# A change to a kernel

A Trainium2 kernel in raw Bass. Each change is traced through the code before it is run; then its result is given, and at the end why.

## The inputs

From the reference program:

~~~python
D_MODEL = 1024
BATCH = 1
SEQ = 512
DEPTH = 2
MEM_LEN = 256
D_FF = 2816
CONV_CH = 256
CONV_W = 31
SC_CH = 256
SC_W = 3
N_HEADS = 8
HEAD_DIM = 64
ATT_W = N_HEADS * HEAD_DIM
IDX_HEADS = 4
IDX_DIM = 64
TOPK_MAX = 256
Q_BLOCK = 128
ROPE_THETA = 10000.0
XA_HEADS = 4
XA_DIM = D_MODEL // XA_HEADS
MIX_W = CONV_CH + SC_CH + ATT_W
SPLIT_SIZES = (CONV_CH, CONV_CH,
               SC_CH, SC_CH, SC_CH,
               ATT_W, ATT_W, ATT_W,
               IDX_HEADS * IDX_DIM, IDX_DIM, IDX_HEADS)
N_IN = sum(SPLIT_SIZES)
SPLIT_POINTS = tuple(int(v) for v in np.cumsum(SPLIT_SIZES)[:-1])
IDX_SCALE = (IDX_HEADS ** -0.5) * (IDX_DIM ** -0.5)
RET_HEADS = 4
RET_QK_DIM = 64
RET_V_DIM = 128
RET_CHUNK = 128
DIFF_HEADS = 4
DIFF_HEAD_DIM = 64
DIFF_V_DIM = 2 * DIFF_HEAD_DIM
FFN_HIDDEN = ((int(math.ceil(8 * D_MODEL / 3)) + 255) // 256) * 256
NORM_EPS = 1e-6
RET_Q_W = RET_HEADS * RET_QK_DIM
RET_V_W = RET_HEADS * RET_V_DIM
DIFF_V_W = DIFF_HEADS * DIFF_V_DIM
def setup_inputs(seed=0):
    out = dict(first_inputs(seed))
    for name, value in second_inputs(seed + 1).items():
        if name != "x":
            out[name + "_2"] = value
    return out
def setup_inputs(seed=0):
    import zlib
    import numpy as np
    out = dict(_drawn_inputs(seed))
    spreads = {}
    factors = {'ffn1_norm': 3.291,
     'conf_ln_g': 4.903,
     'conf_ln_b': 4.841,
     'xa_norm': 8.0,
     'mem_norm': 8.0,
     'ffn2_norm': 5.337,
     'final_norm': 3.314,
     'ret_norm_2': 17.005,
     'diff_norm_2': 12.894,
     'ffn_norm_2': 2.979,
     'final_norm_2': 8.119}
    for name, (base, spread) in spreads.items():
        noise = np.random.default_rng([zlib.crc32(name.encode()), seed]).standard_normal(out[name].shape)
        drawn = base * np.exp(spread * noise) if base else spread * noise
        out[name] = __import__('jax').numpy.asarray(drawn.astype(out[name].dtype))
    for name, factor in factors.items():
        out[name] = (out[name] * factor).astype(out[name].dtype)
    return out
~~~

## The kernel

This version passes the check below. Parts that the changes do not touch are left out, as marked.

~~~python
import math
from contextlib import ExitStack, contextmanager, nullcontext
import numpy as np
import concourse.bass as bass
from concourse import mybir
F32 = mybir.dt.float32
F32R = mybir.dt.float32r
I32 = mybir.dt.int32
ACT = mybir.ActivationFunctionType
ALU = mybir.AluOpType
AX_X = mybir.AxisListType.X
P = 128
S = 512
D = 1024
F = 2816
KT = D // P
NQ = S // P
# ... lines 18 to 36 left out
C_ID, C_ONE, C_ROT, C_DIST, C_NEG, C_DEC, C_BIG, C_INV = 0, 128, 256, 384, 896, 1408, 1920, 2048
# ... lines 38 to 101 left out
def constants():
# ... lines 103 to 109 left out
    c[:, C_DIST:C_DIST + S] = dist
    c[:, C_NEG:C_NEG + S] = np.where(dist >= 0, 0.0, -BIG)
    c[:, C_DEC:C_DEC + S] = np.where(m - p >= 0, m - p, 1e9)
    c[:, C_BIG:C_BIG + P] = np.where(np.arange(P)[None, :] <= p, 0.0, BIG)
    inv = (10000.0 ** (-np.arange(0, 64, 2) / 64)).astype(np.float32)
    c[:, C_INV] = inv[np.arange(P) % 32] * np.where(np.arange(P) % 64 < 32, 1.0, -1.0)
    c[:, C_ONE:C_ONE + P] = 1.0
    return c
class At:
    def __init__(self, base, i=0):
        self.base, self.i = base, i
        self.slot, self.no, self.turn = base % RING, base + 4 * i, base // RING + i
    def plus(self, c):
        return At(self.base + c, self.i)
def swapped(n, c):
    return c if (n - c % 2) % RING < 3 else c ^ 1
class Chain:
    def __init__(self, sem):
        self.sem, self.base, self.k = sem, 0, 0
    def done(self, eng, ins):
        ins.then_inc(self.sem, 1)
        self.k += 1
        eng.wait_ge(self.sem, self.base + self.k)
    @contextmanager
    def loop(self, eng, start, end, per):
        base, k = self.base, self.k
        with eng.Fori(start, end) as i:
            self.base = base + (i - start) * per
            yield i
            assert self.k == k + per, f"per should be {self.k - k}"
        self.base, self.k = base, k + per * (end - start)
def two_blocks(nc, A, out):
    ctx = ExitStack()
    with ctx:
        def sb(name, shape, dt=F32):
            return ctx.enter_context(nc.sbuf_tensor(name, shape, dt))
        def sem(name):
            return ctx.enter_context(nc.semaphore(name))
# ... lines 148 to 153 stand in the diff
        rstd = sb("rstd", [P, S])
        small = sb("small", [P, 128])
# ... lines 156 to 161 stand in the diff
        sums = sb("sums", [P, 8 * HC])
        with ExitStack() as operands:
            u_hi, u_lo, h_hi, h_lo = (
                operands.enter_context(nc.sbuf_tensor(n, [P, KT * S], F32R)) for n in ("u_hi", "u_lo", "h_hi", "h_lo"))
        spare = sb("spare", [P, 4 * KT * S])
        U_HI, U_LO, H_HI = 0, KT, 2 * KT
        bank = [ctx.enter_context(nc.psum_tensor(f"bank{i}", [P, S], F32)) for i in range(8)]
        def from_slot(n):
            return [bank[(n + i) % RING] for i in range(RING)] + bank[RING:]
        def two_slots(w, p, k):
            slots = slice(p.slot, p.slot + 2) if p.slot < 3 else slice(0, RING, 3)
            return w[:, slots, k * P:(k + 1) * P]
        def block_at(p, t, banks=None):
            o = banks[t // 2] if banks else bank[(p.slot + t // 2) % RING]
            return o[:, t % 2 * 2 * P:t % 2 * 2 * P + 2 * P]
        def view(at, n):
            return mem[:, at:at + n]
        def tile(t, k, n=1):
            if isinstance(k, int):
                return t[:, k * S:(k + n) * S]
            return t[:, bass.ds(k * S, n * S)]
        def col(k):
            return par[:, k:k + 1] if isinstance(k, int) else par[:, bass.ds(k, 1)]
# ... lines 185 to 194 stand in the diff
        conv = [view(15108, S), view(15620, S)]
        gate_t, tanh_t, up_t = view(0, S), view(S, S), view(2 * S, S)
        kept, part_2, part_3 = view(3 * S, S), view(4 * S, HS), view(4 * S + HS, HS)
        w_sum = view(10752, 4 * HC)
        u_half = sums.rearrange("p (k s n) -> p k s n", s=2, n=HS)
        t_sum = [u_half[:, 0:4, 0, :], u_half[:, 0:4, 1, :], u_half[:, 4:8, 1, :], u_half[:, 4:8, 0, :]]
        t_sign = [1.0, 1.0, -1.0, 1.0]
        pair_s = [[tile(spare, U_HI + 2 * b + i) for i in range(2)] for b in range(4)]
        early_s = [[spare[:, S * k + at:S * k + at + P * (i + 1)] for k, at in to]
                   for i, to in enumerate((((H_HI, 0), (H_HI, P)), ((H_HI + 1, 0), (H_HI + 1, 2 * P)), ((3 * KT, 0), (3 * KT + 1, 0))))]
        def pair_of(i):
            return early_s[i] if i < 3 else pair_s[i % 4]
        px = [tile(spare, U_HI + 4 + i)[:, 0:MEM] for i in range(4)]
        q_t, k_t, v_t = view(0, 2048), view(2048, 2048), view(4096, 2048)
        work = [view(6144 + WTILES[t], P * (t + 1)) for t in range(NQ)]
        pt = [[view(7424 + 1664 * i, 2048) for i in range(2)],
              [spare[:, U_LO * S + 1664 * i:U_LO * S + 1664 * i + 2048] for i in range(2)]]
        q_idx = [view(7424 + S * h, S) for h in range(2)]
        halves = q_idx
        idx_halves = [view(2048 + S * i, S) for i in range(C_AV)]
        a_pad = [view(9472 + (PAD + S) * i, PAD + S) for i in range(2)]
        k_idx = view(10556, S)
        tap_t = [tile(spare, H_HI + 6 + i) for i in (0, 1, KT, KT + 1)]
        rot_c, rot_s, rstd_2 = (tile(spare, H_HI + i) for i in (4, 5, KT + 4))
        relu_t = [view(8448 + S * i, S) for i in range(2)]
        c_pad = [view(11520 + (SC_PAD + S) * i, SC_PAD + S) for i in range(2)]
        b_gate = [view(12548 + S * i, S) for i in range(2)]
        yb_t = [view(10752, S), b_gate[0]]
        sc_t = tap_t[0]
        qx = view(0, 4096)
        km, vm = view(4096, 2048), view(6144, 2048)
        mem_in = view(8192, 2048)
        ptx = [view(10240 + 1024 * i, 1024) for i in range(2)]
        dq_t, dk_t, dv_t = view(0, 1024), view(1024, 1024), view(2048, 2048)
        rq_t, rk_t, rv_t = view(4096, 1024), view(5120, 1024), view(6144, 2048)
        d_pt = [view(8192 + P * (t * (t + 1) // 2), P * (t + 1)) for t in range(NQ)]
        d_s = [[view(9472 + P * (t * (t + 1) + j * (t + 1)), P * (t + 1)) for j in range(2)] for t in range(NQ)]
# ... lines 232 to 246 left out
        j_diag, j_scale = y_buf[0], conv[1]
# ... lines 248 to 250 left out
        var, inv = small[:, 24:28], small[:, 28:32]
# ... lines 252 to 261 left out
        j_var, j_inv = ln_var, ln_inv
# ... lines 263 to 280 left out
        stat_mm, stat_var, stat_inv, stat_diag, stat_bc, rstd_set = (
            sem(n) for n in ("stat_mm", "stat_var", "stat_inv", "stat_diag", "stat_bc", "rstd_set"))
# ... lines 283 to 315 left out
        block = ctx.enter_context(nc.Block())
        @block.sync
        def _(sp_e):
            def load(p, w, l, k0, kn, c, width=P):
                sp_e.wait_ge(split, p.no + 1)
                dst = raw[:, p.slot, 0:kn * P].rearrange("p (k n) -> p k n", n=P)[:, :, 0:width]
                cols = slice(c, c + width) if isinstance(c, int) else bass.ds(c, width)
# ... lines 323 to 337 left out
            def load_plain(n, l, name, chunks, first=0, values=False):
                with sp_e.Fori(0, chunks // 4) as i:
                    for j in range(4):
                        load(At(n + j, i), W[name], l, 0, KT, (i * 4 + (first + (swapped(n + j, j) if values else j))) * P)
            sp_e.dma_start(const[:, 0:2 * P], A["consts"][:, 0:2 * P]).then_inc(first_in, 16)
# ... lines 343 to 367 left out
            sp_e.dma_start(const[:, 2 * P:C_N], A["consts"][:, 2 * P:C_N]).then_inc(setup_in, 16)
            for l in range(2):
# ... lines 370 to 383 left out
                load_plain(n + O_KV + 8, l, "xa_wkv", 8, first=8, values=True)
# ... lines 385 to 394 left out
                sp_e.dma_start(out[0, t * P:(t + 1) * P, :], y_out[:, t * D:(t + 1) * D]).then_inc(stored, 16)
            sp_e.wait_ge(stored, 16 * NQ)
        @block.tensor
        def _(pe):
            mm = nc.tensor.matmul
            def chunk(p, rhs_hi, rhs_lo, kn=KT, last=None, n=S, ks=None, order=None, to=None, after=None):
                order = order or range(kn)
                ks = ks or order
                if ks[0] == order[0]:
                    pe.wait_ge(split, p.no + RING + 1)
                    if after is None:
                        pe.wait_ge(taken, p.no + 1)
                    elif after is not FREE:
                        pe.wait_ge(taken, after + RING + 1)
                s = p.slot
                for k in ks:
                    if last is not None and k >= kn - 2:
                        pe.wait_ge(last[0], last[1] - (kn - 1 - k))
                    w = slice(k * P, (k + 1) * P)
                    r = slice(k * n, (k + 1) * n)
                    o = (to or bank[s])[:, 0:n]
                    mm(o, w_hi[:, s, w], rhs_hi[:, r], start=k == order[0], stop=False)
                    mm(o, w_hi[:, s, w], rhs_lo[:, r], start=False, stop=False)
                    ins = mm(o, w_lo[:, s, w], rhs_hi[:, r], start=False, stop=k == order[-1])
                if ks[-1] == order[-1]:
                    ins.then_inc(tiles, 1)
            def stat(q):
                pe.wait_ge(sq_sum, 8 * q - (q == 12))
                if q == 12:
                    pe.wait_ge(last_squared, 1)
                for t in range(NQ):
                    ins = mm(bank[7][:, t:t + 1], sumsq[:, t * P:(t + 1) * P], one, start=True, stop=q < 12)
                    if q == 12:
                        ins = mm(bank[7][:, t:t + 1], last_square[:, t * P:(t + 1) * P], one, start=False, stop=True)
                if q == 8:
                    for t in range(NQ):
                        ins = mm(bank[7][:, NQ + t:NQ + t + 1], j_sum[:, t * P:(t + 1) * P], one, start=True, stop=True)
# ... lines 432 to 438 stand in the diff
                    pe.wait_ge(u_ready, 8 * q + 6)
                chunk(p, u_hi, u_lo, last=last if j == 0 else None)
                if j == 0 and q and q != 8:
                    stat(q)
                if j == 1 and q and q != 8:
                    spread(q)
            def product(o, w, rhs):
                for k in range(KT // 2):
                    (wh, wl), (rh, rl) = w(k), rhs(k)
                    mm(o, wh, rh, start=k == 0, stop=False)
                    mm(o, wh, rl, start=False, stop=False)
                    ins = mm(o, wl, rh, start=False, stop=k == KT // 2 - 1)
                return ins
            def fast_pair(p, m, fast):
                p1 = p.plus(1)
                m1, m5 = bank[p.slot][:, 0:HS], bank[p.slot][:, HS:S]
                m2, m3 = bank[p1.slot][:, 0:HS], bank[p1.slot][:, HS:S]
                m6, m7, m4 = (bank[RING + i][:, 0:HS] for i in range(3))
                def plain_w(slot, half):
                    return lambda k: tuple(w[:, slot, half * HC + k * P:half * HC + (k + 1) * P] for w in (w_hi, w_lo))
                def summed_w(j):
                    return lambda k: tuple(w[:, j * HC + k * P:j * HC + (k + 1) * P] for w in (sum_hi, sum_lo))
                def plain_u(half, tokens):
                    return lambda k: tuple(u[:, (4 * half + k) * S + tokens * HS:(4 * half + k) * S + (tokens + 1) * HS]
                                           for u in (u_hi, u_lo))
                def summed_u(j):
                    return lambda k: (t_hi[:, j, k, :], t_lo[:, j, k, :])
                pe.wait_ge(split, p.no + RING + 1)
                pe.wait_ge(taken, p1.no + 1)
                product(m1, plain_w(p.slot, 0), plain_u(0, 0))
                product(m2, plain_w(p.slot, 1), plain_u(1, 0)).then_inc(tiles, 1)
                pe.wait_ge(t_split, T_COUNT * (fast + 1))
                pe.wait_ge(s_split, m + 2)
                product(m5, summed_w(S1), summed_u(T1)).then_inc(w_mm, 1)
                product(m6, summed_w(S2), summed_u(T2)).then_inc(w_mm, 1)
                product(m3, summed_w(S4), plain_u(1, 1)).then_inc(w_mm, 1)
                product(m7, summed_w(S3), summed_u(T3)).then_inc(w_mm, 1)
                pe.wait_ge(split, p1.no + RING + 1)
                product(m4, plain_w(p1.slot, 1), summed_u(T4)).then_inc(tiles, 1)
            def result_transpose(k):
# ... lines 479 to 481 left out
                for t in range(NQ):
                    ins = nc.tensor.transpose(bank[4 + k % 2][:, t * P:(t + 1) * P], z_in[:, k * S + t * P:k * S + (t + 1) * P], ident)
                ins.then_inc(x_tr, 1)
            def ffn(n, q, f, end=False):
                for g, (f0, fn) in enumerate(F_GROUPS):
                    if g == 0:
# ... lines 488 to 491 left out
                        for j in range(0 if q else 1, 4):
# ... lines 493 to 495 left out
                            if not q and j == 1:
                                pe.wait_ge(x_set, KT)
                                pe.wait_ge(par_in_set, 16 * 15)
                                for t in range(3):
                                    ins = nc.tensor.transpose(bank[6][:, t * P:(t + 1) * P], par_in[:, t * P:(t + 1) * P], ident)
# ... lines 501 to 532 left out
            def transposes(e, src, blocks, to, width=P):
                for j in range(blocks):
                    ins = nc.tensor.transpose(bank[to][:, j * P:(j + 1) * P], src[:, j * P:(j + 1) * P], ident)
                ins.then_inc(e, 1)
            def values(p, hi, lo, blocks, outs, last, n=S, after=None):
# ... lines 538 to 543 left out
                for t, o in zip(blocks, outs):
                    for k in range(KT):
                        u = slice(k * n + t * P, k * n + (t + 1) * P)
                        mm(o, hi[:, u], two_slots(w_hi, p, k), start=k == 0, stop=False)
                        mm(o, hi[:, u], two_slots(w_lo, p, k), start=False, stop=False)
                        ins = mm(o, lo[:, u], two_slots(w_hi, p, k), start=False, stop=k == KT - 1)
# ... lines 550 to 553 left out
            def values_half(n, c, hi, lo, to=None, after=None):
                p, blocks = At(n - c % 2), (2, 3) if c % 2 else (0, 1)
                values(p, hi, lo, blocks, [block_at(p, t, to) for t in blocks], NQ - 1, after=after)
            pe.wait_ge(first_in, 32)
            nc.tensor.transpose(bank[3][:, 0:2 * KT], par_in[0:2 * KT, 0:P], const[0:2 * KT, C_ID:C_ID + 2 * KT]).then_inc(par_tr, 1)
            for t in range(NQ):
                pe.wait_ge(x_landed[t], 16)
                for k in range(KT - 1):
                    if t == 0 and X_BANK[k] == 3:
                        pe.wait_ge(par_set, 1)
                    ins = nc.tensor.transpose(bank[X_BANK[k]][:, t * P:(t + 1) * P], x_in[:, t * D + k * P:t * D + (k + 1) * P], ident)
# ... lines 565 to 568 left out
            for t in range(NQ):
                k = KT - 1
                ins = nc.tensor.transpose(bank[X_BANK[k]][:, t * P:(t + 1) * P], x_in[:, t * D + k * P:t * D + (k + 1) * P], ident)
            ins.then_inc(x_tr, 1)
            for l in range(2):
# ... lines 574 to 577 left out
                for c in range(C_V2):
# ... lines 579 to 585 left out
                    if p == 1:
                        pe.wait_ge(taken, n0 + RING + 1)
                        for t in range(NQ):
                            ins = nc.tensor.transpose(bank[7][:, 4 * t:4 * t + 4], y_buf[0][64:68, t * P:(t + 1) * P],
                                                      const[64:68, C_ID + 64:C_ID + 68])
# ... lines 591 to 594 left out
                    if 3 <= p < 6:
                        for i in range(4 * p - 12, 4 * p - 8):
                            t, h = 1 + i // 4, i % 4
                            rows = slice(64 * (h % 2), 64 * (h % 2) + 64)
                            if i >= 4:
                                pe.wait_ge(idx_relu, 12 * l + i - 3)
                            mm(bank[I_BANK[i % 4]][:, 0:P * (t + 1)], q_idx[h // 2][rows, t * P:(t + 1) * P],
                               k_idx[rows, 0:P * (t + 1)], start=True, stop=True).then_inc(idx_mm, 1)
                s0, t0 = SCORES1 * l, TRANS1 * l
                def pv_pair(c):
# ... lines 605 to 609 left out
                    for j in range(NQ):
                        for e in range(2):
                            at = j * S + 64 * (2 * c + e)
                            ins = mm(turned[2][64 * e:64 * e + 64, j * P:S], v_t[:, at:at + 64],
# ... lines 614 to 617 left out
                for i in range(16 + LAG + 2):
                    if i < 16:
# ... lines 620 to 626 left out
                        for e in range(2):
                            rows = slice(64 * e, 64 * e + 64)
                            ins = mm(turned[D_BANK[i % 2][e]][:, 0:P * (t + 1)], q_t[rows, c * S + t * P:c * S + (t + 1) * P],
# ... lines 630 to 641 left out
                    for t in LATE_BLOCKS.get(i, ()):
                        values(At(n0 + C_V2), u_hi, u_lo, (t,), [block_at(At(n0 + C_V2), t)], NQ - 1)
                    if n >= 5 and n % 4 == 1:
                        pv_pair(n // 4 - 1)
                    if i == 6:
                        pe.wait_ge(taken, n0 + N_IN1 + RING)
                        pe.wait_ge(tap_added, ADDED * (l + 1))
                        mm(turned[3][:, :], ones, conv[0], start=True, stop=False)
                        mm(turned[3][:, :], ones, conv[1], start=False, stop=True).then_inc(ln_mean, 1)
                    if i == 9:
                        pe.wait_ge(ln_sq, 2 * l + 2)
                        for t in range(NQ):
                            for c in range(2):
                                ins = mm(turned[3][:, t:t + 1], y_buf[c][:, t * P:(t + 1) * P], one, start=c == 0, stop=c == 1)
                        ins.then_inc(ln_mm, 1)
                    if i == 12:
                        pe.wait_ge(ln_d, l + 1)
                        mm(turned[3][:, :], ones, rope_t, start=True, stop=True).then_inc(ln_bc, 1)
# ... lines 660 to 682 left out
                for c in range(8):
# ... lines 684 to 687 left out
                    if 2 <= c < 6:
# ... lines 689 to 692 left out
                        for k in range(2):
                            for t in range(2):
                                ins = nc.tensor.transpose(bank[S_BANK[r % 2]][:, (2 * k + t) * P:(2 * k + t + 1) * P],
                                                          mem_in[:, t * D + (2 * r + k) * P:t * D + (2 * r + k + 1) * P], ident)
# ... lines 697 to 700 left out
                for g in range(4):
                    p = At(n0 + 2 * g)
                    values(p, h_hi, h_lo, (0, 1), [bank[p.slot][:, 0:MEM], bank[p.slot][:, MEM:2 * MEM]], 1, n=MEM)
                s0, t0 = SCORES1 * l + 16, TRANS1 * l + 32
                pe.wait_ge(taken, n0 + RING)
                for i in range(16 + LAG + 2):
                    if i < 16:
# ... lines 708 to 713 left out
                        for c in range(2):
                            ins = mm(turned[S_BANK[i % 3]][:, 0:MEM], qx[:, (2 * h + c) * S + t * P:(2 * h + c) * S + (t + 1) * P],
# ... lines 716 to 723 left out
                    if n >= 5 and n % 4 == 1:
                        h = n // 4 - 1
                        pe.wait_ge(t_set, t0 + 4 * h + 4)
                        for d in range(2):
                            if 2 * h + d >= 3:
                                pe.wait_ge(o_ready, PV1 * l + 4 + 2 * h + d - 2)
                            for j in range(2):
                                ins = mm(turned[(2 * h + d + 1) % 3][:, :], vm[:, j * D + (2 * h + d) * P:j * D + (2 * h + d + 1) * P],
# ... lines 732 to 735 left out
            for l in range(2):
# ... lines 737 to 750 left out
                def d_scores(i):
# ... lines 752 to 757 left out
                    for j in range(2):
                        rows = slice(64 * j, 64 * j + 64)
                        ins = mm(bank[4 + j][:, 0:P * (t + 1)], dq_t[rows, at + t * P:at + (t + 1) * P],
# ... lines 761 to 771 left out
                def d_values(i):
# ... lines 773 to 781 left out
                    for j in range(t + 1):
                        ins = mm(bank[7][:, t * P:(t + 1) * P], d_pt[t][:, j * P:(j + 1) * P],
# ... lines 784 to 789 left out
                def r_scores(r):
# ... lines 791 to 797 left out
                    for x_ in range(2):
                        rows = slice(64 * x_, 64 * x_ + 64)
                        ins = mm(r_bank[x_][:, 0:S - j * P], rk_t[rows, e * S + j * P:e * S + (j + 1) * P],
                                 rq_t[rows, e * S + j * P:(e + 1) * S], start=True, stop=True)
                    ins.then_inc(r_mm, 1)
                def r_values(h):
# ... lines 804 to 807 left out
                    for t in range(NQ):
                        for j in range(t + 1):
                            ins = mm(r_bank[x_][:, t * P:(t + 1) * P], sd[x_][j][:, (t - j) * P:(t - j + 1) * P],
# ... lines 811 to 818 left out
                for c in range(24):
# ... lines 820 to 833 left out
                    if l == 0 and c == 4:
                        pe.wait_ge(j_diag_set, 1)
                        pe.wait_ge(rstd_set, q + 1)
                        mm(bank[7][:, :], ones, j_diag, start=True, stop=True).then_inc(j_bc, 1)
# ... lines 838 to 879 left out
        def _(act):
# ... lines 881 to 889 left out
            def keep_rstd(q):
                act.wait_ge(stat_bc, q + 1)
# ... lines 892 to 1028 left out
            for l in range(2):
# ... lines 1030 to 1036 left out
                for c in range(C_V2 + 1):
# ... lines 1038 to 1049 left out
                    if 0 <= p < C_AV:
                        act.wait_ge(idx_sined, C_AV * l + p + 1)
                        for h in range(4 if p else 2):
                            at, to = 32 * h, 32 * (h ^ 1)
                            act.dma_start(idx_halves[p][to:to + 32, :], y_buf[p % 2][at:at + 32, :]).then_inc(idx_changed[p], 16)
                    if C_Q <= p < C_V:
# ... lines 1056 to 1060 left out
                        for h in range(4):
                            at, to = 32 * h, 32 * (h ^ 1)
                            act.dma_start(halves[p % 2][to:to + 32, :], y_buf[p % 2][at:at + 32, :]).then_inc(changed[p % 2], 16)
                    if c in (C_AG, C_AG + 1):
                        act.wait_ge(taken, n0 + c + RING + 1)
                        a(y_buf[c % 2], y_buf[c % 2], ACT.Tanh, scale=0.5).then_inc(a_tanh, 1)
# ... lines 1067 to 1081 left out
                    if C_V <= c < C_V2:
                        values_stored(2 * l, n0 + c, c - C_V, v_t, inv)
# ... lines 1084 to 1090 left out
                for i in range(16 + LAG + 3):
# ... lines 1092 to 1104 left out
                    if i in (15, 16):
# ... lines 1106 to 1110 left out
                        a(y_buf[c], conv[c], ACT.Tanh, scale=0.5).then_inc(ln_t, 1)
# ... lines 1112 to 1120 left out
                    if i in (2, 4):
                        c = C_V2 + i // 2 - 1
                        values_stored(2 * l, n0 + c, c - C_V, v_t, inv, more=False)
# ... lines 1124 to 1188 left out
            for l in range(2):
# ... lines 1190 to 1193 left out
                token_scale = inv if l else j_inv
                def decays(e):
                    if e:
                        act.wait_ge(r_dec, 8 * l + 4)
                    for x_ in range(2):
                        a(decay_t[x_], const[:, C_DEC:C_DEC + S], ACT.Exp, scale=LOG_GAMMA[2 * e + x_]).then_inc(dec_set, 1)
# ... lines 1200 to 1227 left out
                for c in range(24):
# ... lines 1229 to 1236 left out
                    if c == 2:
                        act.wait_ge(stat_diag, q + 1)
# ... lines 1239 to 1273 left out
                        r_round(0)
                    if c in VALUES2 and c % 2:
                        step(At(L + c - 1))
                        step(At(L + c))
                r_round(1)
                for h in (2, 3):
                    r_copy(h)
                for h in (2, 3):
                    r_round(h)
                plain_finish(L + O2_OUT, 9 + 2 * l, G_FFNN2 + 8 * l)
                ffn(L + O2_FFN, 9 + 2 * l, 4 + l, G_ATTN2 + 8 * (l + 1), more=l == 0)
            act.wait_ge(stat_inv, 13)
            act.wait_ge(x_set, 24)
            for t in range(2):
                yt = y_out[:, t * D:(t + 1) * D]
                a(yt, yt, ACT.Copy, scale=inv[:, t:t + 1]).then_inc(y_scaled[t], 1)
        @block.vector
        def _(v):
            tt, ts, stt = nc.vector.tensor_tensor, nc.vector.tensor_scalar, nc.vector.scalar_tensor_tensor
            chain = Chain(chain_v)
            def rest_of_weights(p, ahead=RING):
                v.wait_ge(rounded, p.no + ahead + 1)
                tt(w_lo[:, p.slot, :], raw[:, p.slot, :], f32(w_hi[:, p.slot, :]), ALU.subtract).then_inc(split, 1)
            def rest(dst_hi, dst_lo, src, scale, e):
                stt(dst_lo, src, scale, f32(dst_hi), ALU.mult, ALU.subtract).then_inc(e, 1)
            def scaled(dst, p, factor=1.0, src=None):
                v.wait_ge(tiles, p.no + 1)
                stt(dst, (src or bank[p.slot])[:, :], factor, rstd[:, :], ALU.mult, ALU.mult).then_inc(taken, 1)
            def values_taken(v0, n, c, dst, scales, to=None, more=True):
                p, at = At(n - 1), 3 * S + c // 2 * 2 * P
                v.wait_ge(tiles, p.no + 2)
                v.wait_ge(v_set, v0 + c // 2 * 3 + 3)
                ts(dst[:, at:at + 2 * P], block_at(p, 3, to), scales[:, 3:4], None, ALU.mult).then_inc(taken, 2)
                if more:
                    rest_of_weights(p)
                    rest_of_weights(p.plus(1))
            def make_diag(values, to, e):
# ... lines 1311 to 1316 stand in the diff
                if q == 8:
                    chain.done(v, ins)
                    chain.done(v, nc.vector.reciprocal(j_var, var))
                    chain.done(v, stt(j_var, bank[7][:, NQ:2 * NQ], 1.0 / D, j_var, ALU.mult, ALU.mult))
                    ins = ts(j_var, j_var, EPS, None, ALU.add)
                ins.then_inc(stat_var, 1)
# ... lines 1323 to 1329 stand in the diff
                v.wait_ge(u_rounded, k + 8 * q + 1)
                rest(tile(u_hi, k), tile(u_lo, k), tile(x, k), col(gain), u_ready)
            def rest_of_sums(m):
                v.wait_ge(s_rounded, m + 1)
                tt(sum_lo[:, :], w_sum, f32(sum_hi[:, :]), ALU.subtract).then_inc(s_split, 1)
            def summed(q, j):
                t0 = T_COUNT * FAST[q]
                b11, b12, b22, b21 = t_sum
                if j == T1:
                    v.wait_ge(t_src, KT * (FAST[q] + 1))
                    ins = tt(b11, b11, b12, ALU.subtract)
                elif j == T3:
                    v.wait_ge(t_made, t0 + 1)
                    ins = tt(b12, b22, b12, ALU.subtract)
                elif j == T2:
                    ins = tt(b22, b22, b11, ALU.add)
                else:
                    v.wait_ge(t_made, t0 + 3)
                    ins = tt(b21, b22, b21, ALU.subtract)
                ins.then_inc(t_made, 1)
            def rest_of_summed(q, j):
                v.wait_ge(t_rounded, T_COUNT * FAST[q] + j + 1)
                stt(t_lo[:, j], t_sum[j], t_sign[j], f32(t_hi[:, j]), ALU.mult, ALU.subtract).then_inc(t_split, 1)
            def residual(p, k, factor):
                v.wait_ge(tiles, p.no + 1)
                stt(tile(x, k), bank[p.slot][:, :], factor, tile(x, k), ALU.mult, ALU.add).then_inc(taken, 1)
            def result(k):
                v.wait_ge(x_tr, 8 + k + 1)
                nc.vector.tensor_copy(y_out.rearrange("p (t d) -> p t d", t=NQ)[:, :, k * P:(k + 1) * P],
                                      bank[4 + k % 2][:, :].rearrange("p (t n) -> p t n", n=P)).then_inc(x_set, 1)
            def ffn(n, q, f, gain, factor, more=True):
                for g, (f0, fn) in enumerate(F_GROUPS):
                    fast = quick(q, g)
                    def gate(p, f_at):
                        if f_at is not None:
                            v.wait_ge(f_ready, F_TILES * f + (f_at - 1) + 1)
                        v.wait_ge(tiles, p.no + 1)
                        tt(gate_t, bank[p.slot][:, :], rstd[:, :], ALU.mult).then_inc(taken, 1)
                    def up(p, f_at, h_at):
# ... lines 1369 to 1371 left out
                        chain.done(v, stt(gate_t, tanh_t, 1.0, gate_t, ALU.add, ALU.mult))
# ... lines 1373 to 1385 left out
                    def fast_up(p, m, f_at, h_at):
                        v.wait_ge(w_mm, m * 4 + 8)
                        chain.done(v, tt(part_3, bank[RING + 1][:, 0:HS], part_2, ALU.add))
                        stt(up_t[:, HS:S], part_3, -1.0, kept[:, HS:S], ALU.mult, ALU.subtract)
                        v.wait_ge(tiles, p.no + 1)
                        chain.done(v, stt(up_t[:, 0:HS], part_3, -1.0, bank[RING + 2][:, 0:HS], ALU.mult, ALU.subtract))
                        tt(up_t, up_t, rstd[:, :], ALU.mult).then_inc(taken, 1)
                        v.wait_ge(f_tanh, F_TILES * f + f_at + 1)
                        chain.done(v, stt(gate_t, tanh_t, 1.0, gate_t, ALU.add, ALU.mult))
# ... lines 1395 to 1443 left out
                        for k in range(5, KT):
                            result(k)
                        continue
                    after = q + 1 if end else q + g
                    with out_turns(v, after if end or not after else None) as turn:
                        for i in (turn if (end or not after) and after in FAST else [turn]):
                            for j in range(4):
                                if not (q or g):
                                    v.wait_ge(t_src, i * 4 + j + 1)
                                residual(At(n + j, i), i * 4 + j, factor)
                                rest_of_weights(At(n + j, i))
                                if not (q or g):
                                    k = i * 4 + j
                                    if k in (3, 4, 5, 6):
                                        rest_of_summed(q, T_ORDER[k - 3])
                                    if k in (2, 3, 4, 5):
                                        summed(q, T_ORDER[k - 2])
                                if end:
                                    finish(q + 1, i * 4 + j, i * 4 + (gain + j))
                    n = n + 8
            def plain_finish(n, q, gain):
                with out_turns(v, q) as turn:
                    for i in (turn if q in FAST else [turn]):
                        for j in range(4):
                            residual(At(n + j, i), i * 4 + j, 1.0)
                            rest_of_weights(At(n + j, i))
                            finish(q, i * 4 + j, i * 4 + (gain + j))
            def normalise(i, p, s_at):
                v.wait_ge(p_exp, s_at + 1)
                chain.done(v, nc.vector.reciprocal(row_inv[i % 4], row_sum[i % 4]))
                ts(p, p, row_inv[i % 4], None, ALU.mult).then_inc(p_norm, 1)
            v.sem_inc(split, RING)
            v.sem_inc(taken, RING)
            v.sem_inc(s_made, 2)
            v.sem_inc(s_split, 1)
            v.sem_inc(w_mm, 4)
            v.wait_ge(par_tr, 1)
# ... lines 1481 to 1486 stand in the diff
            for j in (1, 2):
                rest_of_weights(At(j), 0)
            v.wait_ge(x_squared, NQ)
# ... lines 1490 to 1496 stand in the diff
                chain.done(v, tt(pr, pr, lam_in[:, (2 * i + 1) * P:(2 * i + 2) * P], ALU.mult))
                ins = nc.vector.tensor_reduce(lam_s[:, 2 * i:2 * i + 2], pr.rearrange("p (l d) -> p l d", l=2), AX_X, ALU.add)
                if i == 0:
                    chain.done(v, ins)
            ins.then_inc(par_set, 1)
            chain.done(v, nc.vector.tensor_copy(ang, pos_i))
            chain.done(v, ts(ang, ang, const[:, C_INV:C_INV + 1], None, ALU.mult))
            chain.done(v, ts(turns, ang, 1.0 / (2 * math.pi), ROUND, ALU.mult, ALU.add))
            chain.done(v, ts(turns, turns, ROUND, None, ALU.subtract))
            chain.done(v, stt(ang, turns, -TWO_PI[0], ang, ALU.mult, ALU.add))
            chain.done(v, stt(ang, turns, -TWO_PI[1], ang, ALU.mult, ALU.add))
            stt(cos_t[:, :], turns, -TWO_PI[2], ang, ALU.mult, ALU.add).then_inc(tab_set, 1)
            def tables():
                v.wait_ge(lam_exp, 1)
                chain.done(v, tt(neg_lam, lam_s[:, 2:4], lam_s[:, 0:2], ALU.subtract))
                for l in range(2):
                    chain.done(v, ts(neg_lam[:, l:l + 1], neg_lam[:, l:l + 1], -LAM_INIT[l], None, ALU.add))
                v.wait_ge(par_tr, 2)
                chain.done(v, nc.vector.tensor_copy(par[:, 2 * KT:G_N], bank[6][:, 2 * KT:G_N]))
                ts(par[:, G_DW:G_DWB], par[:, G_DW:G_DWB], 0.5, None, ALU.mult)
                for l in range(2):
                    ts(par[:, G_DIF + l:G_DIF + l + 1], par[:, G_DIF + l:G_DIF + l + 1], 1.0 - LAM_INIT[l], None, ALU.mult)
                tt(par[:, G_JOINT:G_JOINT + KT], par[:, G_FINAL:G_FINAL + KT], par[:, G_ATTN2:G_ATTN2 + KT], ALU.mult)\
                    .then_inc(par_set, 1)
                v.wait_ge(tab_sin, 1)
                chain.done(v, stt(cos_t[:, :], sin_t[:, :], -2.0, sin_t[:, :], ALU.mult, ALU.mult))
                chain.done(v, ts(cos_t[:, :], cos_t[:, :], 1.0, None, ALU.add))
                stt(sin_t[:, :], sin_t[:, :], 2.0, cos_half, ALU.mult, ALU.mult).then_inc(tab_set, 1)
                v.wait_ge(par_set, 3)
            for l in range(2):
                L = L1_AT[l]
                turned = from_slot(L + O_OUT)
                ffn(L, 4 * l, 2 * l, G_MIX + 8 * l, 0.25)
                n0, q, r0 = L + O_MIX, 4 * l + 1, ROPES * l
                def rotary(p, dst, factor=1.0, rows=P):
                    at = At(n0 + p)
                    v.wait_ge(tiles, at.no + 1)
                    tt(y_buf[p % 2][0:rows, :], bank[at.slot][0:rows, :], rot_s[0:rows, :], ALU.mult).then_inc(idx_sined, 1)
                    if rows < P:
                        tt(y_buf[0][64:68, :], bank[at.slot][64:68, :], rstd[64:68, :], ALU.mult)
                    stt(dst[0:rows, :], bank[at.slot][0:rows, :], factor, rot_c[0:rows, :], ALU.mult, ALU.mult).then_inc(taken, 1)
# ... lines 1538 to 1541 left out
                def sine_and_cosine(p, factor=1.0):
                    at = At(n0 + p)
                    v.wait_ge(tiles, at.no + 1)
                    tt(y_buf[p % 2], bank[at.slot][:, :], rot_s, ALU.mult).then_inc(sined, 1)
                    stt(bank[at.slot][:, :], bank[at.slot][:, :], factor, rot_c, ALU.mult, ALU.mult).then_inc(cosined, 1)
                def combine_halves(p, dst, factor):
                    v.wait_ge(changed[p % 2], 64 * (4 * l + (p - C_Q) // 2 + 1))
                    v.wait_ge(cosined, 8 * l + p - C_Q + 1)
                    stt(dst, halves[p % 2], factor, bank[At(n0 + p).slot][:, :], ALU.mult, ALU.add).then_inc(taken, 1)
# ... lines 1551 to 1560 left out
                def take(c):
# ... lines 1562 to 1570 left out
                    elif c < C_BG:
                        scaled(y_buf[c % 2], at)
# ... lines 1573 to 1591 left out
                for c in range(C_V2):
# ... lines 1593 to 1602 left out
                    if c == 2:
                        combine(0, k_idx, rows=64)
                        v.wait_ge(wi_tr, l + 1)
                        ts(w_idx, bank[7][:, 0:16], 1.0 / 16, None, ALU.mult).then_inc(wi_set, 1)
# ... lines 1607 to 1613 left out
                    elif (c - C_V) % 2:
                        top_rounds(rounds_before(c - 1), rounds_before(c))
                        values_taken(10 * l, n0 + c, c - C_V, v_t, inv, more=False)
# ... lines 1617 to 1621 left out
                    if 3 <= p < 6:
                        for i in range(4 * p - 12, 4 * p - 8):
# ... lines 1624 to 1628 left out
                            base = work[t] if h else const[:, C_NEG + S - n:C_NEG + S]
                            stt(work[t], relu_t[i % 2][:, 0:n], w_idx[:, 4 * t + h:4 * t + h + 1], base, ALU.mult, ALU.add)\
                                .then_inc(idx_add, 1)
                        v.wait_ge(idx_add, 12 * l + 4 * p - 8)
                    if p in (C_AG, C_AG + 1):
# ... lines 1634 to 1636 left out
                        stt(ap, y_buf[p % 2], 1.0, ap, ALU.add, ALU.mult).then_inc(a_glu, 1)
# ... lines 1638 to 1645 left out
                for i in range(16 + LAG + 4):
                    if i == 3:
                        reciprocals(2).then_inc(r_inv, 1)
                    if i < 16:
# ... lines 1650 to 1656 left out
                        mask = work[t] if t else const[:, C_BIG:C_BIG + P]
# ... lines 1658 to 1662 left out
                    if 1 <= i < 17:
# ... lines 1664 to 1666 left out
                        elif i > EARLY:
                            chain.done(v, reciprocals(i - 1))
                            for e in range(2):
                                p_ = pair_of(i - 1)[e][:, 0:n]
                                ins = ts(p_, p_, row_inv[2 * b + e], None, ALU.mult)
# ... lines 1672 to 1674 left out
                    if i == 5:
                        values_taken(10 * l, n0 + C_V2 + 1, 3, v_t, inv, more=False)
# ... lines 1677 to 1687 left out
                    if i == 7:
                        v.wait_ge(ln_mean, l + 1)
                        for c in range(2):
                            stt(conv[c], turned[3][:, :], -1.0 / 256, conv[c], ALU.mult, ALU.add).then_inc(ln_cent, 1)
                    if i == 10:
                        v.wait_ge(ln_mm, l + 1)
                        ts(ln_var, turned[3][:, 0:NQ], 1.0 / 256, LN_EPS, ALU.mult, ALU.add).then_inc(ln_v, 1)
                    if i == 11:
                        v.wait_ge(ln_i, l + 1)
                        make_diag(ln_inv, rope_t, ln_d)
# ... lines 1698 to 1701 left out
                    if i in (16, 17):
                        c = i - 16
                        v.wait_ge(ln_t, 2 * l + c + 1)
                        stt(conv[c], y_buf[c], 1.0, conv[c], ALU.add, ALU.mult).then_inc(a_glu, 1)
# ... lines 1706 to 1711 left out
                for c in range(8):
# ... lines 1713 to 1720 left out
                    if c == 1:
                        v.wait_ge(mem_i, l + 1)
                        for t in range(2):
                            mt = mem_in[:, t * D:(t + 1) * D]
                            ins = ts(mt, mt, mem_inv[:, t:t + 1], None, ALU.mult)
                        ins.then_inc(mem_n, 1)
                    if 3 <= c < 7:
                        r = c - 3
                        for k in range(2 * r, 2 * r + 2):
                            v.wait_ge(gm_rounded, 8 * l + 2 * r + 2)
                            ks = slice(k * MEM, (k + 1) * MEM)
# ... lines 1732 to 1765 left out
            for l in range(2):
# ... lines 1767 to 1770 left out
                token_scale = inv if l else j_inv
# ... lines 1772 to 1784 left out
                def d_reduce(i):
                    h, t = divmod(i, NQ)
                    n = P * (t + 1)
                    if t == 0:
                        chain.done(v, stt(bias_t, const[:, C_DIST:C_DIST + S], SLOPE[h], const[:, C_NEG:C_NEG + S],
                                          ALU.mult, ALU.subtract))
# ... lines 1791 to 1797 left out
                def d_normalise(i):
# ... lines 1799 to 1803 left out
                    chain.done(v, ts(r1_, r1_, neg_lam[:, l:l + 1], None, ALU.mult))
                    chain.done(v, ts(p1, p1, r1_, None, ALU.mult))
                    stt(p0, p0, r0_, p1, ALU.mult, ALU.add).then_inc(p_norm, 1)
# ... lines 1807 to 1816 left out
                def variance(sums, e):
                    ts(sums, sums, 1.0 / P, EPS, ALU.mult, ALU.add).then_inc(e, 1)
                def gate(h):
                    v.wait_ge(g_tanh, 4 * l + h + 1)
                    chain.done(v, stt(gate_s[h], tanh_g[h % 2], 1.0, gate_s[h], ALU.add, ALU.mult))
                def gated(h):
                    v.wait_ge(r_out, 4 * l + h + 1)
                    stt(z_t[h], z_t[h], 0.5, gate_s[h], ALU.mult, ALU.mult).then_inc(r_gated, 1)
# ... lines 1825 to 1827 left out
                for c in range(24):
# ... lines 1829 to 1852 left out
                    if l == 0 and 4 <= c < 12:
# ... lines 1854 to 1856 left out
                        stt(tile(x, k), tile(x, k), col(G_FINAL + k), j_scale, ALU.mult, ALU.mult).then_inc(x_set, 1)
# ... lines 1858 to 1886 left out
            ts(var, bank[7][:, 0:NQ], 1.0 / D, EPS, ALU.mult, ALU.add).then_inc(stat_var, 1)
            v.wait_ge(stat_inv, 13)
            v.wait_ge(x_set, 24)
            for t in range(2, NQ):
                yt = y_out[:, t * D:(t + 1) * D]
                ts(yt, yt, inv[:, t:t + 1], None, ALU.mult).then_inc(y_scaled[t], 1)
        @block.gpsimd
        def _(pool):
            tt, ts = nc.gpsimd.tensor_tensor, nc.gpsimd.tensor_scalar
            chain = Chain(chain_p)
            def add_square(k):
                chain.done(pool, tt(square, tile(x, k), tile(x, k), ALU.mult))
                tt(sumsq, sumsq, square, ALU.add).then_inc(sq_sum, 1)
# ... lines 1900 to 1916 left out
            def norm_inv(q):
                pool.wait_ge(stat_var, q + 1)
                if q == 8:
                    chain.done(pool, tt(j_inv, j_var, minus_half[:, 0:NQ], ALU.pow))
                tt(inv, var, minus_half[:, 0:NQ], ALU.pow).then_inc(stat_inv, 1)
            def fast_sums(n, q):
                fast = FAST[q]
                pool.wait_ge(stat_diag, q + 1)
# ... lines 1925 to 1949 left out
            for l in range(2):
# ... lines 1951 to 1969 left out
                for c in range(2):
                    g = G_SC + 2 * SC_TAPS * l + c
                    chain.done(pool, ts(yb_t[c], c_pad[c][:, 0:S], col(g), None, ALU.mult))
                    for j in (1, 2):
                        chain.done(pool, ts(sc_t, c_pad[c][:, j:j + S], col(g + 2 * j), None, ALU.mult))
# ... lines 1975 to 1977 left out
                for c in range(2):
                    pool.wait_ge(ln_cent, 2 * l + c + 1)
                    tt(y_buf[c], conv[c], conv[c], ALU.mult).then_inc(ln_sq, 1)
# ... lines 1981 to 1985 left out
                chain.done(pool, ts(mem_var, mem_var, 1.0 / D, EPS, ALU.mult, ALU.add))
# ... lines 1987 to 1992 left out
            for l in range(2):
# ... lines 1994 to 2000 left out
                for h in range(2):
                    power(d_var, slice(4 * h, 4 * h + 4), d_var_set, 4 * l + h + 1, d_inv_set)
                power(r_var, slice(0, 8), r_var_set, 2 * l + 1, r_inv_set)
                for h in (2, 3):
                    power(d_var, slice(4 * h, 4 * h + 4), d_var_set, 4 * l + h + 1, d_inv_set)
                power(r_var, slice(8, 16), r_var_set, 2 * l + 2, r_inv_set)
# ... lines 2007 to 2040 left out
~~~

## The check

Each version is built for the chip and then run in the instruction-level simulator with its race detector on. The run must end, and the outputs must be finite and agree with the reference within bounds. A version can fail by a data race, a semaphore race, a deadlock, NaN or inf, wrong values, a read of memory that it has not written, or a refusal by the build. The simulator fills memory that was never written with NaN and refuses most reads of bytes that still belong to an earlier tile.

## Change 1, to the kernel above

~~~diff
--- before.py
+++ after.py
@@ -148,6 +148,9 @@
         x = sb("x", [P, KT * S])
         raw = sb("raw", [P, RING, CH])
         w_hi, w_lo = sb("w_hi", [P, RING, CH], F32R), sb("w_lo", [P, RING, CH], F32R)
+        with ExitStack() as operands:
+            before_ones = operands.enter_context(nc.sbuf_tensor("before_ones", [P, C_ONE], F32))
+            ones_r = operands.enter_context(nc.sbuf_tensor("ones_r", [P, P], F32R))
         const = sb("const", [P, C_N])
         par = sb("par", [P, G_N])
         cos_t, sin_t = sb("cos_t", [P, S]), sb("sin_t", [P, S])
@@ -156,6 +159,10 @@
         with ExitStack() as operands:
             before_t = operands.enter_context(nc.sbuf_tensor("before_t", [P, 5 * S], F32))
             t_hi, t_lo = (operands.enter_context(nc.sbuf_tensor(n, [P, 4, KT // 2, HS], F32R)) for n in ("t_hi", "t_lo"))
+            after_t = operands.enter_context(nc.sbuf_tensor("after_t", [P, 14084 - 10752], F32))
+            diag_hi = operands.enter_context(nc.sbuf_tensor("diag_hi", [P, S], F32R))
+            after_hi = operands.enter_context(nc.sbuf_tensor("after_hi", [P, S], F32))
+            diag_lo = operands.enter_context(nc.sbuf_tensor("diag_lo", [P, S], F32R))
         mem = sb("mem", [P, 16140])
         with ExitStack() as operands:
             sum_hi, sum_lo = (operands.enter_context(nc.sbuf_tensor(n, [P, 4 * HC], F32R)) for n in ("sum_hi", "sum_lo"))
@@ -185,10 +192,9 @@
         def f32(ap):
             return ap.bitcast(F32)
         ident = const[:, C_ID:C_ID + P]
-        ones = const[:, C_ONE:C_ONE + P]
-        one = const[:, C_ONE:C_ONE + 1]
+        ones, one = f32(ones_r[:, :]), f32(ones_r[:, 0:1])
         y_buf = [view(13572, S), view(14084, S)]
-        square, diag = y_buf
+        square = y_buf[0]
         last_square = view(15108, S)
         rope_t = view(14596, S)
         sumsq = rope_t
@@ -432,7 +438,8 @@
                 ins.then_inc(stat_mm, 1)
             def spread(q):
                 pe.wait_ge(stat_diag, q + 1)
-                mm(bank[7][:, :], ones, diag, start=True, stop=True).then_inc(stat_bc, 1)
+                mm(bank[7][:, :], ones_r[:, :], diag_hi[:, :], start=True, stop=False)
+                mm(bank[7][:, :], ones_r[:, :], diag_lo[:, :], start=False, stop=True).then_inc(stat_bc, 1)
             def first_two(p, q, j, **kw):
                 last = (u_ready, 8 * q + 8)
                 if j == 0:
@@ -1311,6 +1318,14 @@
                 for t in range(NQ):
                     ins = ts(to[:, t * P:(t + 1) * P], ident, values[:, t:t + 1], None, ALU.mult)
                 ins.then_inc(e, 1)
+            def split_diag(values):
+                for t in range(NQ):
+                    ins = ts(diag_hi[:, t * P:(t + 1) * P], ident, values[:, t:t + 1], None, ALU.mult)
+                chain.done(v, ins)
+                for t in range(NQ):
+                    at = slice(t * P, (t + 1) * P)
+                    ins = stt(diag_lo[:, at], ident, values[:, t:t + 1], f32(diag_hi[:, at]), ALU.mult, ALU.subtract)
+                ins.then_inc(stat_diag, 1)
             def norm_scale(q):
                 v.wait_ge(stat_mm, q)
                 ins = ts(var, bank[7][:, 0:NQ], 1.0 / D, EPS, ALU.mult, ALU.add)
@@ -1323,7 +1338,7 @@
                 v.wait_ge(stat_inv, q + 1)
                 if q == 8:
                     chain.done(v, tt(j_inv, j_inv, inv, ALU.mult))
-                make_diag(j_inv if q == 8 else inv, diag, stat_diag)
+                split_diag(j_inv if q == 8 else inv)
                 if q == 8:
                     make_diag(inv, j_diag, j_diag_set)
             def finish(q, k, gain):
@@ -1481,6 +1496,7 @@
             nc.vector.tensor_copy(par[:, 0:2 * KT], bank[3][:, 0:2 * KT]).then_inc(par_set, 1)
             v.wait_ge(par_set, 1)
             rest_of_weights(At(0), 0)
+            nc.vector.tensor_copy(ones_r[:, :], const[:, C_ONE:C_ONE + P])
             for k in range(KT):
                 v.wait_ge(u_rounded, k + 1)
                 rest(tile(u_hi, k), tile(u_lo, k), bank[X_BANK[k]][:, :], col(G_FFN1 + k), u_ready)
@@ -1490,7 +1506,7 @@
             ts(var, var, 1.0 / D, EPS, ALU.mult, ALU.add).then_inc(stat_var, 1)
             rest_of_weights(At(3), 0)
             v.wait_ge(stat_inv, 1)
-            make_diag(inv, diag, stat_diag)
+            split_diag(inv)
             v.wait_ge(setup_in, 16 * 6)
             for i in range(2):
                 pr = lam_in[:, 2 * i * P:(2 * i + 1) * P]
~~~

### Trace

1. The hunks in order.
- Allocation near `w_hi`: `before_ones` [P, 128] F32 and `ones_r` [P, 128] F32R in a temporary stack, just before `const`.
- Allocation near `t_hi`: `after_t`, `diag_hi`, `after_hi` and `diag_lo` in the temporary stack before `mem`.
- Names: `ones` and `one` become fp32 views of `ones_r`; `diag` disappears, and `square` is `y_buf[0]` as before.
- PE `spread`: one fp32 matmul into bank 7 becomes two F32R matmuls, with one `stat_bc` increment.
- Vector: new `split_diag`, with eight instructions, one `chain.done` and one `stat_diag` increment.
- `norm_scale` and the startup path call `split_diag` instead of `make_diag(..., diag, stat_diag)`.
- Vector startup: a `tensor_copy` from `const[:, C_ONE:C_ONE + P]` to `ones_r`.

2. Where is `ones_r`? Both tensors are released when the `with` closes, and `const` is allocated next, as `spare` follows `u_hi` through `h_lo`. `before_ones` covers columns 0..127 and `ones_r` covers 128..255. `C_ONE` is 128, so `ones_r` is exactly `const[:, 128:256]`. `const` runs past 2048 columns (`C_INV = 2048`), so it covers both. No SBUF is added. The new copy is therefore in place.

3. Is an in-place copy safe? The Trainium skill's VectorE page warns about output that partially overlaps its input, because in two-port mode the second port writes the second half early. Here source and destination coincide exactly, so each element is replaced only by itself and no shifted element is read. The value 1.0 is unchanged by rounding to F32R. This closes.

4. Who wrote those bytes before the copy? The DMA `const[:, 0:2 * P]` increments `first_in` by 16. The PE executes `pe.wait_ge(first_in, 32)`, then the transpose with `.then_inc(par_tr, 1)`. Vector begins with `v.wait_ge(par_tr, 1)`. The DMA is therefore ordered before the copy through the PE. The later DMA writes `const[:, 2 * P:C_N]`, columns 256 onward, and does not touch `ones_r`. The transposes in flight read `ident`, columns 0..127, so they do not collide with the copy either.

5. The copy carries no increment. Can the PE read `ones_r` or `one` too early? The first printed use for normalisation 0 is the spread, guarded by `pe.wait_ge(stat_diag, q + 1)`. Its increment comes from the last instruction of `split_diag(inv)`, later on the Vector queue. Engine-attached increments fire at completion, and the Vector queue is strict FIFO; the `chain.done` in `split_diag` also stands between. `stat` does not run for q = 0: `norm_scale` waits `stat_mm, q`, and startup takes `var` after `x_squared`. Later stats and the `ones` products (`ln_mean`, `ln_bc`, `j_bc`) come after that point in the PE program. Unprinted readers of `ones` before the spread cannot be excluded, but none is printed.

6. Where are the two halves? Taking `HS` as 256 from `view(4 * S, HS)` and the half-width slices, `before_t` is 2560 columns and `t_hi`, `t_lo` are 4*4*256 = 4096 each, ending at 10752. `after_t` adds 3332, to 14084. `diag_hi` is 14084..14595, exactly the old `diag`, `y_buf[1]`. `after_hi` passes over 14596..15107, which is `rope_t` and `sumsq`. `diag_lo` is 15108..15619, the place of `conv[0]` and `last_square`. The end, 15620, is under 16140, so `mem` still covers the stack.

7. Does `diag_hi` bring new conflicts? Its bytes are those of the former `diag`, written at the same points and read by the same `spread`. The second PE read ends before `stat_bc`. Nothing is released earlier than before.

8. Does `diag_lo` overwrite live `conv[0]`? In the mixer, `conv[0]` is read by PE for `ln_mean`, by Pool for `ln_sq`, and last rewritten by Vector with `stt(conv[c], y_buf[c], 1.0, conv[c], ...)` at i = 16. Its consumer converts it for the output product; those products raise `tiles`, which `residual` waits on, and `residual` precedes the next normalisation. The next `split_diag` is thus behind the last mixer use along that path. The conversion lines are left out.

9. Can `conv[0]` be rewritten while `spread` still reads `diag_lo`? Spread for the mixer, q = 1 or 5, runs after PE chunk 1. Its `stat_bc` releases `keep_rstd` on ACT, and the gates of the convolution inputs are made by `scaled(y_buf[c % 2], at)`, which multiplies by `rstd`. They then pass through the tanh and `a_glu`, so the taps are behind the spread. `conv[1]` is `j_scale`, at 15620, next to `diag_lo` without overlap.

10. Does `last_square` collide? It is waited on only when q == 12. The final code computes `var` and uses `inv` directly for `y_out`, so there is no spread 12. Spread 11 is before the whole last FFN, whose operands use `rstd`.

11. At startup and in the second block, other names may lie at 15108: the lines with `pos_i`, `ang`, `lam_in` and `decay_t` are left out. Printed views such as `d_s` (up to 12032), `w_sum` (taking `HC` as 512, to 12800), `ptx` (12288) and `b_gate` (13572) do not reach it. No conflict is shown, but this cannot be proved.

12. Does `split_diag` compute the right halves? For t = 0..3, `diag_hi` is `ident * values[:, t]` rounded to F32R. `chain.done(v, ins)` waits for the fourth write, and FIFO covers the first three. Then `stt` gives `ident * values - f32(diag_hi)`, the same form as `rest`. Off-diagonal entries are 0 - 0. All operands are SBUF with partition start 0, so there is no quadrant trouble. The output dtype is F32R, as with `w_lo`.

13. Does the added `chain.done` break a `per` count? `norm_scale` already has `chain.done` under `q == 8` and waits on fixed values such as `stat_inv, q + 1`, with one increment per q. It is a straight-line call, so a loop's `per` does not include it. For q = 8, `j_inv` is completed by its own `chain.done` before the split reads it; `inv` comes with `stat_inv`.

14. Are the PE instructions legal? Both operands are F32R, 128 by 128 stationary and 128 by 512 moving, one full bank of output. The first has `start=True`, which the Trainium skill's PSUM page says clears the bank's bits and overwrites; the second has `start=False` and adds. `stat_bc` sits on the second, and matmuls complete in order. The count per q is still one. Hi plus lo times exact ones recovers `rstd` to nearly fp32 accuracy, as the split weights do.

15. Semaphores: `stat_diag` receives one increment at startup and one per `norm_scale`, as before; `j_diag_set` is untouched. No wait lost its producer.

16. No printed line yields a failure. The riskiest access is the write of `diag_lo` into the `conv[0]` bytes; the printed closing lines are `v.wait_ge(tiles, p.no + 1)` in `residual` before it and the `stat_bc`/`rstd` dependency after it. The residual risk is an unprinted buffer at 15108. The forecast is a pass.

Verdict before the run: it passes the check (chance of passing: 79 in 100).

### Result

The version passed the check. It also gave the right result on a Trainium2 chip.

## Why change 1 passed

A near version read memory that it had not written, or went out of bounds:

~~~text
RuntimeError: Attempt to read data for sbuf tensor const (id: 12) accessed memory that's potentially conflicting with
  - ones_r (line 153, 
~~~

From that version to this one:

~~~diff
--- before.py
+++ after.py
@@ -193,6 +193,5 @@
             return ap.bitcast(F32)
         ident = const[:, C_ID:C_ID + P]
-        ones = const[:, C_ONE:C_ONE + P]
-        one = const[:, C_ONE:C_ONE + 1]
+        ones, one = f32(ones_r[:, :]), f32(ones_r[:, 0:1])
         y_buf = [view(13572, S), view(14084, S)]
         square = y_buf[0]
@@ -1498,5 +1497,5 @@
             v.wait_ge(par_set, 1)
             rest_of_weights(At(0), 0)
-            nc.vector.tensor_copy(ones_r[:, :], ones)
+            nc.vector.tensor_copy(ones_r[:, :], const[:, C_ONE:C_ONE + P])
             for k in range(KT):
                 v.wait_ge(u_rounded, k + 1)
~~~

The easiest place to break was the read of the ones matrix, because `ones_r` lies on `const[:, 128:256]`. After `nc.vector.tensor_copy(ones_r[:, :], const[:, C_ONE:C_ONE + P])` those bytes belong to `ones_r`. The check's text gives the rule that the simulator refuses most reads of bytes that still belong to an earlier tile; the message shows it applied to a read of `const` against `ones_r`.

The line that keeps it right is `ones, one = f32(ones_r[:, :]), f32(ones_r[:, 0:1])`. The fp32 readers, such as `stat` and `ln_mean`, then read under the name that wrote the bytes last. The copy itself may read `const`, since its `first_in` data still belongs to `const` at that point.

The near version kept `ones = const[:, C_ONE:C_ONE + P]`. Its message says a read of `const` conflicts with `ones_r`. The reader is not named; likely it is a matmul using `one` or `ones` after the copy. The copy's source changes as well because the new `ones` would name unwritten `ones_r` bytes; that mixture was not run.

The other overlay, `diag_lo` on `conv[0]`, is spaced by `stat_bc` and `rstd` after it, and by the path through `residual` before it, which partly runs through left-out lines.

The trace in hindsight. The forecast was right. Steps 2 to 5 placed `ones_r` and ordered its copy, but no step tested the tile name of the later reads, which is what the near version broke. Step 16 named `diag_lo` as the riskiest access instead.

Step 10 is false in "Spread 11 is before the whole last FFN": the last `ffn` has q = 9 + 2 = 11, and `spread(q)` stands in `first_two` after `chunk(p, ...)` on that normalisation's operands. The `rstd` dependency still holds.

Step 5 rested on an unprinted call for q = 0, since the printed one requires `q`. Steps 8 and 11 rested on left-out lines, and step 13 on an unprinted call site. The passing run settles these doubts for the simulator, and the chip run gave right values.

To carry over. When a second tensor is laid over part of an existing one and rewritten in place, check that every later read of those bytes uses the new tensor's name, and that the copy which fills it reads the old name.
